# A change to a kernel

A Trainium2 kernel in Tile. Each change is traced through the code before it is run; then its result is given, and at the end why.

## The inputs

From the reference program:

~~~python
D_MODEL = 1024
BATCH = 1
SEQ = 512
DEPTH = 1
D_MIX = 2 * D_MODEL
D_CONV = D_MIX // 2
D_LRU = D_MIX - D_CONV
CONV_GROUPS = 8
LRU_HEADS = 8
LRU_HEAD_DIM = D_LRU // LRU_HEADS
CONV_KERNEL = 31
SHORT_CONV = 4
LRU_C = 8.0
D_IN = 3 * D_CONV + 2 * D_LRU
EPS = 1e-6
N_META = 16
GRID_W = 64
Q_BLOCK = 128
ROPE_THETA = 10000.0
MLA_HEADS = 4
Q_LORA = 256
KV_LORA = 128
NOPE_DIM = 128
ROPE_DIM = 64
V_DIM = 128
QK_DIM = NOPE_DIM + ROPE_DIM
GQA_HEADS = 4
GQA_KV_HEADS = 2
GQA_DIM = 128
AXIAL_HALF = GQA_DIM // 2
MLA_WIDTH = MLA_HEADS * V_DIM
GQA_WIDTH = GQA_HEADS * GQA_DIM
MIX_WIDTH = MLA_WIDTH + GQA_WIDTH
IN_SPLITS = (Q_LORA, KV_LORA, ROPE_DIM, GQA_HEADS * GQA_DIM, GQA_KV_HEADS * GQA_DIM, GQA_KV_HEADS * GQA_DIM)
IN_COLS = sum(IN_SPLITS)
IN_OFFSETS = tuple(int(o) for o in np.cumsum(IN_SPLITS)[:-1])
N_EXPERTS = 32
TOP_K = 4
D_FF = D_MODEL
SWIGLU_LIMIT = 7.0
SWIGLU_ALPHA = 1.702
RMS_EPS = 1e-6
LN_EPS = 1e-5
DEEPNORM_ALPHA = (2.0 * DEPTH) ** 0.25
def setup_inputs(seed=0):
    out = dict(first_inputs(seed))
    for name, value in second_inputs(seed + 1).items():
        if name != "x":
            out[name + "_2"] = value
    return out
def setup_inputs(seed=0):
    import zlib
    import numpy as np
    out = dict(_drawn_inputs(seed))
    spreads = {}
    factors = {'dw_b': 4.444,
     'cln_b': 6.888,
     'pw2_b': 3.803,
     'br': 8.0,
     'bi': 4.67,
     'g_q_a_2': 4.67,
     'g_q_gqa_2': 5.606,
     'g_k_gqa_2': 5.089,
     'b_router_2': 3.538,
     'b_gate_up_2': 8.0,
     'b_down_2': 6.41,
     'ln2_b_2': 2.853}
    for name, (base, spread) in spreads.items():
        noise = np.random.default_rng([zlib.crc32(name.encode()), seed]).standard_normal(out[name].shape)
        drawn = base * np.exp(spread * noise) if base else spread * noise
        out[name] = __import__('jax').numpy.asarray(drawn.astype(out[name].dtype))
    for name, factor in factors.items():
        out[name] = (out[name] * factor).astype(out[name].dtype)
    return out
~~~

## The kernel

This version passes the check below. Parts that the changes do not touch are left out, as marked.

~~~python
from contextlib import ExitStack
import numpy as np
import concourse.bass as bass
import concourse.tile as tile
from concourse import mybir
from concourse._compat import with_exitstack
F32 = mybir.dt.float32
F32R = mybir.dt.float32r
BF16 = mybir.dt.bfloat16
I32 = mybir.dt.int32
AF = mybir.ActivationFunctionType
OP = mybir.AluOpType
PSUM = bass.MemoryType.PSUM
DRAM = bass.MemoryType.DRAM
D = 1024
S = 512
NM = 16
NK = S + NM
HK = NK // 2
NE = 32
# ... lines 21 to 24 left out
POOL_CONV = (0, 2, 4)
POOL_TAPS = {7: 2}
PY = 8
POOL_LN = (0, 1)
BIG = 1024.0
# ... lines 30 to 35 stand in the diff
    inv = (f(10000.0) ** (-np.arange(0, 64, 2, dtype=f) / f(64))).astype(f)
    pos = np.concatenate([np.arange(NM, NK), np.arange(NM)]).astype(f)
    t = np.arange(S)
    row = np.concatenate([t // 64, np.full(NM, -1)]).astype(f)
    col = np.concatenate([t % 64, np.arange(NM)]).astype(f)
    def block(p):
        ang = (p[None, :] * inv[:, None]).astype(f)
# ... lines 43 to 47 left out
    rope = np.stack([np.concatenate([cm, cm]), np.concatenate([sm, sm]),
# ... lines 49 to 51 left out
    sq = np.zeros((128, 5, 128), f)
    sq[:, 0] = np.eye(128, dtype=f)
    sq[p, 1, swap] = 1.0
    sq[:, 2] = (p[:, None] < p[None, :])
    sq[:, 3] = p[None, :] + f(BIG)
    sq[:, 4, 0] = p
    sq[:, 4, 1:33] = np.arange(32)[None, :]
# ... lines 59 to 65 stand in the diff
        self.parts = [(pools, f"wpart{i}") for i in range(2)]
        self.todo, self.raw, self.part = [], [], []
        self.aside = 0
    def add(self, *loads, split=True, n=2048, pieces=1):
        self.todo.append((loads, split, n, pieces))
    def issue(self):
        if not self.todo:
            return
        loads, split, n, pieces = self.todo.pop(0)
        pool, tag = slot = self.slots.pop(0)
        t = pool.tile([128, 2048], F32, tag=tag, name="wraw", bufs=1)
        for view, src in loads:
# ... lines 78 to 82 left out
    def split(self):
        t, s, n, pieces, slot = self.raw.pop(0)
        if not s:
            self.part.append((t, slot))
            return
        self.slots.append(slot)
        pool, tag = slot = self.parts.pop(0)
        self.parts.append(slot)
        hi = pool.tile([128, 2048], F32R, tag=tag + "h", name="whi", bufs=1)
        lo = pool.tile([128, 2048], F32R, tag=tag + "l", name="wlo", bufs=1)
        self.part.append((hi, lo))
        def piece(i):
            c = slice(n * i // pieces, n * (i + 1) // pieces)
            self.nc.scalar.copy(out=hi[:, c], in_=t[:, c])
            cut = c.stop - min(self.aside, c.stop - c.start)
            for eng, c_ in ((self.nc.vector, slice(c.start, cut)), (self.nc.gpsimd, slice(cut, c.stop))):
                if c_.start < c_.stop:
                    eng.tensor_tensor(out=lo[:, c_], in0=t[:, c_], in1=hi[:, c_].bitcast(F32), op=OP.subtract)
            if i == pieces - 1:
                self.issue()
        piece(0)
        self.rest = [lambda i=i: piece(i) for i in range(1, pieces)]
    def release(self, slot):
        self.slots.append(slot)
# ... lines 107 to 112 stand in the diff
        return self.part.pop(0)
@with_exitstack
def block_kernel(ctx, tc, A, out, dbg=None, upto=99):
    nc = tc.nc
    pe, dve, act, pool, sp = nc.tensor, nc.vector, nc.scalar, nc.gpsimd, nc.sync
# ... lines 118 to 121 left out
    const = ctx.enter_context(tc.tile_pool(name="const", bufs=1))
    ps = ctx.enter_context(tc.tile_pool(name="ps", bufs=1, space=PSUM))
    dram = ctx.enter_context(tc.tile_pool(name="dram", bufs=1, space=DRAM))
# ... lines 125 to 129 left out
    def pss(name="pss"):
        return ps.tile([128, 2, 512], F32, tag="s", name=name, bufs=2)
# ... lines 132 to 140 left out
    def split(pl, src, shape, tag, bufs=None, hi_engine=None):
        hi = pl.tile(shape, F32R, tag=tag + "h", name=tag + "h", bufs=bufs)
        lo = pl.tile(shape, F32R, tag=tag + "l", name=tag + "l", bufs=bufs)
        split_to(hi, lo, src)
        return hi, lo
    def split_to(hi, lo, src):
        act.copy(out=hi, in_=src)
        dve.tensor_tensor(out=lo, in0=src, in1=hi.bitcast(F32), op=OP.subtract)
    def bcast(v, pl, tag, bufs=None):
# ... lines 150 to 153 left out
    W = Weights(nc, wp, [(wp, f"wraw{i}") for i in range(RAW)])
# ... lines 155 to 158 left out
    def kn(k, n):
        return lambda t: t[:, :k * n].rearrange("p (k n) -> p k n", k=k)
# ... lines 161 to 212 left out
    NI = ni
    PLACES = [(p, k) for p, its_ in enumerate(PASSES) for k in range(len(its_))]
    PASS_OF = [p for p, _ in PLACES]
# ... lines 216 to 223 left out
        return u
    def add_pass(p, of):
        for _, e, g, q_ in passes(p):
            def src(e=e, g=g, q_=q_):
# ... lines 228 to 234 stand in the diff
    pB = st.enter_context(tc.tile_pool(name="pB", bufs=1))
    px = pX.enter_context(tc.tile_pool(name="px", bufs=1))
    R = px.tile([128, 3, 128], F32, name="R")
    R3 = pB.tile([128, 128], F32, tag="hm", name="R3")
    pool.memset(R, 0.0)
    pool.memset(R3, 0.0)
    x_in = A["x"][0]
    xt = [px.tile([128, D], F32, name=f"x{i}") for i in range(4)]
    for i in range(4):
        sp.dma_start(out=xt[i], in_=x_in[128 * i:128 * i + 128, :])
# ... lines 245 to 253 left out
    sq5 = const.tile([128, 5, 128], F32, name="sq5")
# ... lines 255 to 271 left out
    ones = const.tile([128, 128], F32, name="ones")
    dve.memset(ones, 1.0)
    nT = px.tile([128, 8, S], F32, name="nT")
    ss = const.tile([128, 64], F32, name="ss")
    for i in range(4):
        junk = px.tile([128, D], F32, tag="junk", name="junk", bufs=2)
# ... lines 278 to 284 stand in the diff
        act.copy(out=C[:, i, :], in_=pt[:, 0:128])
    def rows_3():
        row_load(3, 8, A["g_q_a_2"][0].rearrange("(r p) -> r p", p=128))
        for r0, name in ((10, "g_kv_a_2"), (11, "g_q_gqa_2"), (12, "g_k_gqa_2")):
            row_load(3, r0, A[name])
        for r0, name in ((13, "g_o_mla_2"), (17, "g_o_gqa_2"), (21, "ln1_g_2"), (29, "ln1_b_2")):
            row_load(3, r0, A[name][0].rearrange("(r p) -> r p", p=128))
    def col(c0, n=1, t=0):
        return C[:, t, c0:c0 + n]
    norm_g, mod_b, dw_b, cln_g, cln_b = col(0, 8), col(8, 24), col(32, 8), col(40, 8), col(48, 8)
    pw2_b, sc_b, br, bi, lam, sc_w = col(56, 8), col(64, 8), col(72, 8), col(80, 8), col(88, 8), col(96, 32)
    g_q_a, g_kv_a, g_q_g, g_k_g = col(8, 2, 3), col(10, 1, 3), col(11, 1, 3), col(12, 1, 3)
    g_o, l1gc, l1bc = col(13, 8, 3), col(21, 8, 3), col(29, 8, 3)
# ... lines 298 to 304 stand in the diff
    act.activation(out=ca, in_=ptc[:, 0:8], func=AF.Silu)
    macc = px.tile([128, 2048], F32, name="macc")
    def mod_add(k, c0, c1):
        if k == 0:
# ... lines 309 to 316 left out
    for k in range(8):
        pt = psa("ptx")
        for i in range(4):
            pe.transpose(pt[:, 128 * i:128 * i + 128], xt[i][:, 128 * k:128 * k + 128], ident)
        act.copy(out=nT[:, k, :], in_=pt)
    for i in range(3):
        columns(i)
    for q_ in range(4):
        mod_add(7, 512 * q_, 512 * q_ + 512)
    W.ahead(1)
    for hf in range(2):
# ... lines 328 to 331 left out
        for a in range(2):
            dst = (sB, sA)[hf][:, 4 * a:4 * a + 4]
# ... lines 334 to 356 left out
    pY = stY.enter_context(tc.tile_pool(name="pY", bufs=1, side="right"))
# ... lines 358 to 385 left out
    def proj(o, w, m, xs, nk, n):
        (wh, wl) = w
        wv = [t[:, :nk * n].rearrange("p (k n) -> p k n", k=nk) for t in (wh, wl)]
        for k in range(nk):
            mm3(o, [t[:, k, 128 * m:128 * m + 128] for t in wv], [t[:, k, :] for t in xs], k == 0, k == nk - 1)
    acc = pY.tile([128, 8, NK], F32, tag="acc", name="acc")[:, :, 0:S]
# ... lines 392 to 439 left out
    for c in range(8):
# ... lines 441 to 446 left out
        wv = [k8(t) for t in w]
# ... lines 448 to 485 left out
    def gate_weights():
        t, slot = W.get(0)
# ... lines 488 to 492 left out
    def lru_gates(p):
        wri = gw.pop(0)
        for c in (2 * p, 2 * p + 1):
            pr, pi = psa("pr"), psa("pi")
            mm3(pr, [t[:, 128 * (c % 2):128 * (c % 2) + 128] for t in wri], xsp[c], True, True)
            mm3(pi, [t[:, 256 + 128 * (c % 2):384 + 128 * (c % 2)] for t in wri], xsp[c], True, True)
            ix = ixs[c] = vv("ixs")[:, 0:S]
# ... lines 500 to 522 left out
        wg, slot = W.get(0)
# ... lines 524 to 534 left out
    def silu_proj(dst, i, mid=None, beside=None):
# ... lines 536 to 553 left out
    def means():
        pmu = pss("pmu")[:, 0, :]
        rest = [acc[:, c, :] for c in range(8) if c not in summed]
        for t in [csum] + rest:
            pe.matmul(pmu, ones, t, start=t is csum, stop=t is rest[-1])
        for c in range(8):
            dve.scalar_tensor_tensor(out=acc[:, c, :], in0=pmu, scalar=1.0 / D, in1=acc[:, c, :], op0=OP.mult,
                                     op1=OP.subtract)
            sq = vv("sqt")[:, 0:S]
# ... lines 563 to 573 left out
        for q_ in range(2):
# ... lines 575 to 589 left out
    yc = pY.tile([128, 8, NK], F32, tag="acc", name="yc")[:, :, 0:S]
    def yparts(u):
        ys = []
        for n in (2 * u, 2 * u + 1):
            src = yc[:, n, :] if n < 8 else ylru[:, n - 8, :]
# ... lines 595 to 597 left out
    for i in range(4):
        w = W.get(1)
        pps = [psa("pp"), psa("pp")]
        wv = [t.rearrange("p (k n) -> p k n", k=8) for t in w]
# ... lines 602 to 620 left out
    pg = pss("pg")
# ... lines 622 to 633 left out
        for q_ in range(2):
# ... lines 635 to 674 left out
    for slot in extra:
# ... lines 676 to 679 left out
    hT = [pY.tile([128, 8, NK], F32R, tag=t, name=n) for t, n in (("acc", "hTh"), ("ylru", "hTl"))]
# ... lines 681 to 692 left out
        for q_ in range(2):
# ... lines 694 to 709 left out
    def h_T(i):
        for a in range(2):
            pt = psa("pth")
# ... lines 713 to 715 left out
    def meta_T():
        pt = psa("pthm")
# ... lines 718 to 730 left out
    def vg_products(i):
        m = 128 if i < 4 else NM
        pv = psa("pvg")
        wv = [t.rearrange("p (k n) -> p k n", k=8) for t in wvg]
# ... lines 735 to 745 left out
    scr = pB.tile([128, 8, S], F32, tag="hl", name="scr").rearrange("p a b -> p (a b)")
    rope = scr[:, 0:4 * NK].rearrange("p (t n) -> p t n", t=4)
    pool.dma_start(out=rope, in_=A["t_rope"])
    free = [scr[:, NK * n:NK * n + NK] for n in range(4, 7)]
    def take():
# ... lines 751 to 757 stand in the diff
    def w2(t):
        return t.rearrange("p (a n) -> p a n", a=2)
    def zproj(w, n, cols, meta):
        wv = [t[:, :8 * n].rearrange("p (k n) -> p k n", k=8) for t in w]
        if meta:
            o = pss("pz")
            def half(q_):
                for k in range(8):
                    mm3(o[:, q_, 0:HK], [cols(t[:, k, :]) for t in wv],
                        [t[:, k, HK * q_:HK * q_ + HK] for t in hT], k == 0, k == 7)
            return o, half
        o = psa("pz")
        for k in range(8):
            mm3(o, [cols(t[:, k, :]) for t in wv], [t[:, k, 0:S] for t in hT], k == 0, k == 7)
# ... lines 772 to 778 stand in the diff
            m = 128 if i < 4 else NM
            pe.matmul(dst[0:m, i:i + 1], sq[:, 128 * i:128 * i + m], ones[:, 0:1], start=True, stop=True)
    def swapped(parts, n):
        if n == S:
            o = psa("psw")
            pe.matmul(o, permr, parts[0], start=True, stop=False)
# ... lines 785 to 787 left out
        for q_ in range(2):
# ... lines 789 to 814 left out
        dve.tensor_tensor(out=w2(zc[:, 0:NK]), in0=w2(zc[:, 0:NK]), in1=wide(o), op=OP.mult)
    def stat_rsqrt(c0, sums):
        for lo_, hi_, m in ((0, 4, 128), (4, 5, NM)):
            d0, d1 = [t.rearrange("p (i c) -> p i c", c=8)[:, :, c0:c0 + 1] for t in
# ... lines 819 to 826 stand in the diff
        dve.reciprocal(out=t, in_=t)
        dve.tensor_scalar(out=t, in0=t, scalar1=k, scalar2=None, op0=OP.mult)
        dve.tensor_scalar(out=qsn[:, c, :], in0=t, scalar1=-1.0, scalar2=None, op0=OP.mult)
    def taken(src, n, gain, scale):
        t = take()
        act.activation(out=shp(t, n), in_=src, func=AF.Copy, scale=gain)
        if scale is None:
            return t
        sq = take()
# ... lines 836 to 849 left out
    def g_kg(g):
        o, half = zproj(unit(g), 256, cslice(128 * g), True)
        half(0)
        half(1)
        t, sq = taken(wide(o), NK, g_k_g, R128)
# ... lines 855 to 865 left out
    def g_kv():
        wz[0] = W.get(0)
        o, half = zproj(wz[0], 256, cslice(0), True)
# ... lines 869 to 871 left out
        t, sq = taken(wide(o), NK, g_kv_a, R128)
# ... lines 873 to 880 left out
    def g_kpe():
        o, half = zproj(unit(1), 256, cslice(128), True)
# ... lines 883 to 892 left out
    def g_qa(m):
        o = zproj(unit(m), 256, cslice(128 * m), False)
        t, sq = taken(o, S, g_q_a[:, m:m + 1], 1.0 / 16)
# ... lines 896 to 905 left out
    def g_qg(hd):
        o = zproj(unit(hd % 2), 256, cslice(128 * (hd % 2)), False)
        t, sq = taken(o, S, g_q_g, R128)
# ... lines 909 to 952 left out
        for q_ in range(2):
            mm3(pk[:, q_, 0:HK], [t[:, 256 * hd:256 * hd + 128] for t in wkv],
                [t[:, HK * q_:HK * q_ + HK] for t in kvn[0]], True, True)
        kn_[hd] = [pG.tile([128, NK], F32R, tag=f"kgp{hd % 2}{t}", name="kn") for t in "hl"]
        act.copy(out=w2(kn_[hd][0]), in_=wide(pk))
        dve.tensor_tensor(out=w2(kn_[hd][1]), in0=wide(pk), in1=w2(kn_[hd][0]).bitcast(F32), op=OP.subtract)
    P = {}
    def scores(hd, i):
        if hd >= 4:
            parts, sc = [(qgp[hd - 4], kgp[(hd - 4) // 2], 0, 128)], hd - 2
        else:
            b0 = 64 * (hd % 2)
            parts, sc = [(qn_[hd], kn_[hd], 0, 128), (qr[hd // 2], kr[0], b0, b0 + 64)], 1
        s_ = pss("psc")
        for q_ in range(2):
# ... lines 968 to 971 left out
        mx = const.tile([128, 4], F32, tag="mx", name="mx", bufs=4)
        pp = p1.tile([128, NK], F32, tag="P", name="P", bufs=8)
# ... lines 974 to 977 left out
        P[hd, i] = pp
# ... lines 979 to 981 left out
    def divide():
        pp, mx = late.pop(0)
        dve.reciprocal(out=mx[:, 3:4], in_=mx[:, 2:3])
        pool.tensor_scalar(out=pp, in0=pp, scalar1=mx[:, 3:4], scalar2=0.0, op0=OP.mult, op1=OP.add)
    def probs_T(hd, kt):
        m = 128 if kt < 4 else NM
        pt = psa("ptp")
# ... lines 989 to 991 left out
        act.copy(out=hi, in_=pt[0:m])
        return lambda: dve.tensor_tensor(out=lo, in0=pt[0:m], in1=hi.bitcast(F32), op=OP.subtract)
    o2 = pB.tile([128, 2, S], F32, tag="hm", name="o2")
# ... lines 995 to 1002 left out
    def weighed(hd):
# ... lines 1004 to 1009 left out
        sq = o2[:, g, :] if hd % 4 == 0 else pPs[0].tile([128, S], F32, tag="osq", name="osq", bufs=2)
# ... lines 1011 to 1018 left out
    def g_first(pair):
        if pair == 0:
# ... lines 1021 to 1023 left out
            pPs.append(st1.enter_context(tc.tile_pool(name="pP", bufs=1, side="right")))
# ... lines 1025 to 1040 left out
    sums = psa("sums")
# ... lines 1042 to 1050 left out
    for s_, hd in enumerate(heads):
        for kt in range(5):
            if s_ == 7 and late:
                divide()
            rest = probs_T(hd, kt)
# ... lines 1056 to 1087 left out
    h1_d = dram.tile([S, D], F32, name="h1_d")
    acc_d = dram.tile([S, D], F32, name="acc_d")
    pK = ctx.enter_context(tc.tile_pool(name="pK", bufs=1, side="right"))
# ... lines 1091 to 1094 left out
        sp.dma_start(out=hr[:, i, :], in_=h_d[128 * i:128 * i + 128, :])
    rw = pC.tile([128, 8, NE], F32, name="rw")
    sp.dma_start(out=rw, in_=A["w_router_2"][0].rearrange("(k p) e -> p k e", p=128))
    rb = pC.tile([128, NE], F32, name="rb")
    v_ = A["b_router_2"]
    sp.dma_start(out=rb, in_=bass.AP(tensor=v_.tensor, offset=v_.offset, ap=[[0, 128], [1, NE]]))
    W.parts.insert(0, (pK, "wpart2"))
    W.slots += [(pK, f"wraw{RAW + i}") for i in range(RAWK)]
# ... lines 1103 to 1108 stand in the diff
        t = t[:, 0:D + 512]
        lin = t[:, 0:D].rearrange("p (n two) -> p n two", two=2)[:, :, 1]
        dve.tensor_scalar(out=lin, in0=lin, scalar1=1.0, scalar2=None, op0=OP.add)
        act.copy(out=bias_p, in_=t)
        for r in (32, 96):
            dve.tensor_tensor(out=bias_p[r:r + 32], in0=t[r:r + 32], in1=bias_p[r:r + 32].bitcast(F32), op=OP.subtract)
        W.release(slot)
    def add_bias(o, se, g, b=bias_p):
# ... lines 1117 to 1123 left out
    selr = pK.tile([128, NE], F32R, name="selr")
    act.copy(out=selr, in_=sq5[:, 4, 33:65])
    aux = pK.tile([128, 5, 4, NE], BF16, name="aux")
# ... lines 1127 to 1163 left out
    def logits_T(i):
        pt = pss("pth1")
# ... lines 1166 to 1191 left out
    for hf in range(2):
# ... lines 1193 to 1195 left out
        for i in range(4):
            pa, pb = psa("pwa"), psa("pwb")
# ... lines 1198 to 1243 left out
    gf = pK.tile([128, 4, NE], F32, name="gf")
    def gates():
        dve.tensor_tensor(out=gate, in0=ex, in1=sel, op=OP.mult)
        dve.tensor_reduce(out=gs, in_=gate, axis=mybir.AxisListType.X, op=OP.add)
        dve.reciprocal(out=gs, in_=gs)
        dve.scalar_tensor_tensor(out=gf, in0=gate, scalar=1.0 / ALPHA,
# ... lines 1250 to 1257 stand in the diff
    def rows_at(oh, cols, c0=0, c1=5):
        pi_ = psa("pidx")
        for i in range(4):
            pe.matmul(pi_[:, c0:c1], oh[:, i, :], cols(i)[:, c0:c1], start=(i == 0), stop=(i == 3))
# ... lines 1262 to 1275 stand in the diff
        dve.scalar_tensor_tensor(out=gt, in0=pi_[:, 2:3], scalar=pi_[:, 3:4], in1=pi_[:, 4:5], op0=OP.add, op1=OP.add)
        return gt
    oh_ = onehot(posb[:, :, 0:1])
    first = rows_of(rows_at(oh_, lambda i: aux[:, :, i, 0], 0, 2))
    cnt = pK.tile([128, NE], F32, name="cnt")
    dve.tensor_copy(out=cnt, in_=pp_[:, 4 * NE:5 * NE])
# ... lines 1282 to 1288 left out
    AHEAD = 2
    stM = ExitStack()
    pM = stM.enter_context(tc.tile_pool(name="pM2", bufs=1))
    SIG7 = float(1.0 / (1.0 + np.exp(-1.702 * 7.0)))
    def pick(onehot_e, kt):
        pk = pM.tile([128, 512], F32, tag="xi", name="pk")
# ... lines 1295 to 1307 left out
    def transposed(xg, a):
        pt = psa("pxt")
        for k in range(4):
            pe.transpose(pt[:, 128 * k:128 * k + 128], xg[:, 512 * a + 128 * k:512 * a + 128 * k + 128], ident)
        return slice(4 * a, 4 * a + 4), pt.rearrange("p (k n) -> p k n", k=4)
    def swiglu(pg, ac, a=2):
        v2 = pg.rearrange("p a (n two) -> p a n two", two=2)
        sg = pM.tile([128, 2, 256], F32, tag="sg", name="sg", bufs=2)[:, 0:a]
        lp = pM.tile([128, 2, 256], F32, tag="lp", name="lp", bufs=2)[:, 0:a]
        act.activation(out=sg, in_=v2[:, :, :, 0], func=AF.Sigmoid, scale=1.702)
        dve.tensor_scalar(out=lp, in0=v2[:, :, :, 1], scalar1=-6.0, scalar2=8.0, op0=OP.max, op1=OP.min)
# ... lines 1319 to 1327 stand in the diff
            pe.transpose(pt[:, 128 * j:128 * j + 128], ac[:, 256 * c + 128 * j:256 * c + 128 * j + 128], ident)
        return pt[:, 0:256].rearrange("p (k n) -> p k n", k=2)
    def into(parts, k, src):
        split_to(*[t[:, k, :] for t in parts], src)
    pmr = pK.tile([128, NE], F32, name="pmr")
    pm_i = pK.tile([1, NE], I32, name="pm_i")
# ... lines 1334 to 1366 stand in the diff
        yield
        pc = psa("pcol")
# ... lines 1369 to 1375 stand in the diff
        yield
        pp2 = psa("pperm")
        pe.matmul(pp2[:, 0:NE], sq5[0:NE, 4, 65:66].to_broadcast([NE, 128]), Pk[0:NE], start=True, stop=True)
        pe.matmul(pp2[:, NE:2 * NE], pcol[0:NE, 1:2].to_broadcast([NE, 128]), Pk[0:NE], start=True, stop=True)
# ... lines 1380 to 1382 left out
        pg = pp2[:, 256:384].rearrange("p (i e) -> p i e", i=4)
        dve.tensor_copy(out=aux[:, 2], in_=pg)
        dve.tensor_tensor(out=gf, in0=pg, in1=aux[:, 2], op=OP.subtract)
        dve.tensor_copy(out=aux[:, 3], in_=gf)
        dve.tensor_tensor(out=gf, in0=gf, in1=aux[:, 3], op=OP.subtract)
        dve.tensor_copy(out=aux[:, 4], in_=gf)
# ... lines 1389 to 1409 stand in the diff
        xi = pM.tile([128, 2, NX, NE], BF16, tag="xi", name="xi")
        kk_ = sq5[:, 4, 1:1 + NX].unsqueeze(2).to_broadcast([128, NX, NE])
        def ebc(a):
            return a.unsqueeze(1).to_broadcast([128, NX, NE])
        yield
        dve.tensor_tensor(out=xi[:, 0], in0=ebc(off), in1=kk_, op=OP.is_le)
# ... lines 1416 to 1421 left out
        yield
        dve.tensor_tensor(out=xi[:, 1], in0=xi[:, 0], in1=ebc(sq5[:, 4, 1:1 + NE]), op=OP.mult)
        yield
        dve.tensor_reduce(out=xs4[:, 1], in_=xi[:, 1], axis=mybir.AxisListType.X, op=OP.add)
        yield
        dve.tensor_tensor(out=xi[:, 1], in0=xi[:, 0], in1=ebc(pmr), op=OP.mult)
# ... lines 1428 to 1442 stand in the diff
        dve.tensor_copy(out=xrow[:, 0], in_=xs4[:, 1])
        dve.tensor_copy(out=xrow[:, 1], in_=xs4[:, 3])
# ... lines 1445 to 1450 stand in the diff
        if k:
# ... lines 1452 to 1465 stand in the diff
                dve.scalar_tensor_tensor(out=it["tk"][:, i:i + 1], in0=it["pi"][:, 0:1], scalar=S - 128 * i + BIG,
                                         in1=it["pi"][:, 1:2], op0=OP.add, op1=OP.add)
        if n > 1:
            it["gt"] = gates_of(it["pi"])
    def late_gates(n):
        it = its[n]
# ... lines 1472 to 1482 stand in the diff
        for g in range(2):
            for k in range(8):
                it["parts"][g, k] = [t[:, k, :] for t in xp]
# ... lines 1486 to 1497 stand in the diff
            at, to = it["at"], 2 * c
        else:
            if k == 0 and c % 2 == 0:
                it["at"] = x_tile() if c else [pM.tile([128, 8, 128], F32R, tag=t, name=t) for t in ("ath", "atl")]
            at, to = its[n - k]["at"], 4 * k + 2 * (c % 2)
        into(at, slice(to, to + 2), it["pa"].pop(c))
        for j in range(2):
            it["parts"][2, 2 * c + j] = [t[:, to + j, :] for t in at]
# ... lines 1506 to 1515 stand in the diff
            add_bias([it["acc"][g][:, c, :] for c in range(2)], it["se"], g)
        for k in range(2):
            sh, sl_ = it["parts"][g, 2 * q_ + k]
            last = q_ == 3 and k == 1
            for l, r, end in ((sh, wh, False), (sh, wl, False), (sl_, wh, last)):
# ... lines 1521 to 1526 left out
        before, midst = {j: [] for j in range(15)}, {j: [] for j in range(15)}
# ... lines 1528 to 1574 left out
    def of(e, known={}):
# ... lines 1576 to 1580 left out
    def further_tiles():
# ... lines 1582 to 1584 left out
        with tc.For_i(0, total, 1) as it:
            with tc.manual_schedule():
                xr = pM.tile([128, 3], F32, tag="xr", name="xr")
                for k in range(3):
                    sp.dma_start(out=xr[:, k:k + 1], in_=x_d[:, k, bass.ds(it, 1)])
                ei = pM.tile([1, 1], I32, tag="ei", name="ei")
                sp.dma_start(out=ei, in_=xi_d[:, bass.ds(it, 1)])
                er = sp.value_load(ei[0:1, 0:1], min_val=0, max_val=NE - 1)
                gu = w_gu[bass.ds(er, 1)].rearrange("a k n -> (a k) n")
                dn = w_dn[bass.ds(er, 1)].rearrange("a k n -> (a k) n")
                oe = pM.tile([128, NE], F32, tag="oe", name="oe", bufs=2)
                dve.tensor_scalar(out=oe, in0=sq5[:, 4, 1:1 + NE], scalar1=xr[:, 0:1], scalar2=None, op0=OP.is_equal)
                place_, cols_ = pick(oe, xr[:, 1:2])
                pi_ = rows_at(onehot(place_), cols_)
                (ix, xg), gt = rows_of(pi_), gates_of(pi_)
                oer = pM.tile([128, 1], F32, tag="oel", name="oel")
                dve.tensor_scalar(out=oer, in0=sq5[:, 4, 65:66], scalar1=xr[:, 2:3], scalar2=None, op0=OP.is_equal)
                se = oer.to_broadcast([128, 128])
                xT = pM.tile([128, 8, 128], F32R, tag="xTh", name="xTf", bufs=2).bitcast(F32)
# ... lines 1604 to 1609 left out
                for g, (w, src) in enumerate(((gu[:, 0:D], xT), (gu[:, D:], xT), (dn, aT))):
# ... lines 1611 to 1621 left out
                    if g < 2:
                        ac = pM.tile([128, 512], F32, tag="ac", name="ac", bufs=2)
                        for c in range(2):
                            swiglu(p_[c].unsqueeze(1), ac[:, 256 * c:256 * c + 256], 1)
                        for c in range(2):
                            act.copy(out=aT[:, 4 * g + 2 * c:4 * g + 2 * c + 2, :], in_=act_T(ac, c))
                    else:
                        for c in range(2):
                            act.activation(out=y[:, 512 * c:512 * c + 512], in_=p_[c], func=AF.Copy, scale=gt)
# ... lines 1631 to 1636 stand in the diff
    place(1)
    fetch(1)
    its[0] = {"oh": oh_, "cols": lambda i: aux[:, :, i, 0], "ix": first[0], "xg": first[1],
              "se": selr[:, 0:1].to_broadcast([128, 128]), "acc": {}, "ac": {}, "pa": {}, "parts": {}}
    gather(1)
    ordering, lists = order(), further()
# ... lines 1643 to 1648 left out
    for p in range(NE):
        before, midst = beside(p)
        for j, e, g, q_ in passes(p):
# ... lines 1652 to 1671 left out
            ahead = AHEAD - (p == NE - 1 and j >= 10)
            w = W.get(ahead - 1)
            if e in PAIRS:
                a, b = PASSES[e]
                products(a, g, q_, w, lambda: None)
                run(midst[j])
# ... lines 1678 to 1684 stand in the diff
                    for n in range(STATIC, NE):
                        add_pass(n, of)
            elif p > 1:
                next(lists, None)
    it = its.pop(NI - 1)
# ... lines 1690 to 1695 left out
        dve.scalar_tensor_tensor(out=ys[1][:, sl_], in0=it["acc"][2][:, c, :], scalar=it["gt"],
                                 in1=ys[0][:, sl_].bitcast(F32), op0=OP.mult, op1=OP.subtract)
# ... lines 1698 to 1759 left out
~~~

## The check

Each version is built for the chip and then run in the instruction-level simulator with its race detector on. The run must end, and the outputs must be finite and agree with the reference within bounds. A version can fail by a data race, a semaphore race, a deadlock, NaN or inf, wrong values, a read of memory that it has not written, or a refusal by the build. The simulator fills memory that was never written with NaN and refuses most reads of bytes that still belong to an earlier tile. Tile gives a tile its slot at its first write; tiles of one tag take their slots in the order in which the code first writes them, while other ready work may be reordered; a deadlock over slots is found when the kernel is built.

## Change 1, to the kernel above

~~~diff
--- before.py
+++ after.py
@@ -30,6 +30,7 @@
 NROW = 4 * S
 STATIC = 2
 PAIRS = (12, 22)
+SMALL = (2, 3, 5, 6, 8, 9, 11, 13, 14, 16, 18, 19, 21, 23, 24, 26, 28, 29)
 DR_V, DR_LX, DR_G, DR_S, DR_0 = 8, 2, 1, 6, 3
 def _tables():
     f = np.float32
@@ -59,7 +60,13 @@
     sq[:, 4, 33:65] = (p[:, None] % 32 == np.arange(32)[None, :])
     sq[:, 4, 65] = p % 32
     sq[:, 4, 66:70] = (p[:, None] // 32 == np.arange(4)[None, :])
-    return {"t_rope": np.ascontiguousarray(rope.astype(f)), "t_sq": sq}
+    moe = np.zeros((128, 65), f)
+    large = [q_ for q_ in range(STATIC, NE) if q_ not in PAIRS and q_ not in SMALL]
+    for r, q_ in enumerate([*PAIRS, *large, *SMALL, *range(STATIC)]):
+        moe[:, q_] = r
+        moe[:, 32 + q_] = 256 if q_ in PAIRS else 64 if q_ in SMALL else 128
+    moe[:, 64] = p >= 64
+    return {"t_rope": np.ascontiguousarray(rope.astype(f)), "t_sq": sq, "t_moe": moe}
 class Weights:
     def __init__(self, nc, pools, slots):
         self.nc, self.slots = nc, list(slots)
@@ -107,6 +114,11 @@
         self.issue()
     def ahead(self, n):
         while len(self.part) < n and self.raw:
+            self.split()
+    def beyond(self, n):
+        while self.raw and len(self.part) < n:
+            if self.raw[0][1] and sum(not isinstance(b, tuple) for _, b in self.part) > 1:
+                break
             self.split()
     def get(self, ahead=1):
         self.ahead(1 + ahead)
@@ -228,7 +240,7 @@
                 w = of(e)[g == 2]
                 w = w if g == 2 else w[:, 1024 * g:1024 * g + 1024]
                 return w[256 * q_:256 * q_ + 256, :].rearrange("(k p) n -> p k n", p=128)
-            W.add((kn(2, 1024), src))
+            W.add((kn(2, 1024), src), split=e not in SMALL)
     for p in range(STATIC):
         add_pass(p, lambda e: (w_gu[e], w_dn[e]))
     stA, pX, st = ExitStack(), ExitStack(), ExitStack()
@@ -278,7 +290,7 @@
         act.activation(out=junk, in_=xt[i], func=AF.Square, accum_out=ss[:, i:i + 1])
     act.activation(out=ss[:, 4:8], in_=ss[:, 0:4], func=AF.Sqrt, scale=1.0 / D, bias=eps[:, 0:1])
     dve.reciprocal(out=ss[:, 8:12], in_=ss[:, 4:8])
-    C = const.tile([128, 4, 128], F32, name="C")
+    C = pB.tile([128, 4, 128], F32, name="C")
     def columns(i):
         pt = psa("ptr")
         pe.transpose(pt[:, 0:128], R3 if i == 3 else R[:, i, :], ident)
@@ -298,7 +310,7 @@
     def dw_col(j, c):
         n = 8 * j + c
         return C[:, 1 + n // 128, n % 128:n % 128 + 1]
-    V = const.tile([128, 12, 8], F32, name="V")
+    V = pB.tile([128, 12, 8], F32, name="V")
     ca, sA, sB, cvec, ncvec = V[:, 0], V[:, 1], V[:, 2], V[:, 3], V[:, 4]
     ptc = psa("ptc")
     pe.transpose(ptc[:, 0:8], Rc, ident[0:8, 0:8])
@@ -751,7 +763,7 @@
         return free.pop(0)
     def give(*ts):
         free.extend(ts)
-    permr = const.tile([128, 128], F32R, name="permr")
+    permr = pB.tile([128, 128], F32R, name="permr")
     act.copy(out=permr, in_=sq5[:, 1, :])
     def wide(p):
         return p[:, :, 0:HK]
@@ -772,7 +784,7 @@
         return o
     def cslice(c0):
         return lambda t: t[:, c0:c0 + 128]
-    stat = const.tile([128, 2, 40], F32, name="stat")
+    stat = pB.tile([128, 2, 40], F32, name="stat")
     pool.memset(stat, 1.0)
     def colsum(dst, sq, ntile):
         for i in range(ntile):
@@ -819,8 +831,8 @@
                       (stat[0:m, 0, 8 * lo_:8 * hi_], stat[0:m, 1, 8 * lo_:8 * hi_])]
             act.activation(out=d0, in_=sums[0:m, lo_:hi_].unsqueeze(2), func=AF.Sqrt, bias=eps[0:m, 0:1])
             dve.reciprocal(out=d1, in_=d0)
-    qst = const.tile([128, 6, 4], F32, name="qst")
-    qsn = const.tile([128, 6, 4], F32, name="qsn")
+    qst = pB.tile([128, 6, 4], F32, name="qst")
+    qsn = pB.tile([128, 6, 4], F32, name="qsn")
     def q_scale(src, c, k):
         t = qst[:, c, :]
         act.activation(out=t, in_=src, func=AF.Sqrt, bias=eps[:, 0:1])
@@ -1103,6 +1115,8 @@
     W.prefetch()
     l1b = bcast(A["ln1_b_2"], pC, "l1b")
     xg2 = [pK.tile([128, D], F32, name=f"xg{i}") for i in range(2)]
+    moe = pK.tile([128, 65], F32, name="moe")
+    sp.dma_start(out=moe, in_=A["t_moe"])
     bias_p = pK.tile([128, D + 512], F32R, name="bias_p")
     def biases():
         t, slot = W.get(0)
@@ -1250,8 +1264,14 @@
                                  in1=gs.unsqueeze(2).to_broadcast([128, 4, NE]), op0=OP.mult, op1=OP.mult)
     iotab = sq5[:, 3, :]
     nsl = [0]
-    def onehot(place):
+    def onehot(place, small=False):
         oh = pK.tile([128, 4, 128], BF16, tag="oh", name="oh", bufs=2)
+        if small:
+            dims = [128, 4, 2, 64]
+            dve.tensor_tensor(out=oh.rearrange("p i (h n) -> p i h n", h=2),
+                              in0=iotab[:, 0:64].unsqueeze(1).unsqueeze(1).to_broadcast(dims),
+                              in1=place.unsqueeze(3).to_broadcast(dims), op=OP.is_equal)
+            return oh
         dve.tensor_tensor(out=oh, in0=iotab.unsqueeze(1).to_broadcast([128, 4, 128]),
                           in1=place.to_broadcast([128, 4, 128]), op=OP.is_equal)
         return oh
@@ -1262,14 +1282,21 @@
         pi2 = pK.tile([128, 5], F32, tag="pi2", name="pi2", bufs=4)
         dve.tensor_copy(out=pi2[:, c0:c1], in_=pi_[:, c0:c1])
         return pi2
-    def rows_of(pi_):
+    def halves(t):
+        return t.rearrange("s (h n) -> (s h) n", h=2)
+    def rows_of(pi_, small=False):
         ix = pK.tile([128, 1], I32, tag="ix", name="ix", bufs=6)
-        dve.scalar_tensor_tensor(out=ix, in0=pi_[:, 0:1], scalar=float(S), in1=pi_[:, 1:2], op0=OP.add, op1=OP.add)
+        to = pK.tile([128, 1], F32, tag="tok", name="tok", bufs=2) if small else ix
+        dve.scalar_tensor_tensor(out=to, in0=pi_[:, 0:1], scalar=float(S), in1=pi_[:, 1:2], op0=OP.add, op1=OP.add)
         xg = xg2[nsl[0] % 2]
         nsl[0] += 1
-        pool.indirect_dma_start(out=xg, out_offset=None, in_=h1_d[:, :],
+        src, n = h1_d[:, :], S
+        if small:
+            dve.tensor_scalar(out=ix, in0=to, scalar1=2.0, scalar2=moe[:, 64:65], op0=OP.mult, op1=OP.add)
+            xg, src, n = xg[:, 0:512], halves(src), 2 * S
+        pool.indirect_dma_start(out=xg, out_offset=None, in_=src,
                                 in_offset=bass.IndirectOffsetOnAxis(ap=ix, axis=0),
-                                bounds_check=S - 1, oob_is_err=False)
+                                bounds_check=n - 1, oob_is_err=False)
         return ix, xg
     def gates_of(pi_):
         gt = pK.tile([128, 1], F32, tag="gt", name="gt", bufs=6)
@@ -1319,9 +1346,10 @@
         dve.scalar_tensor_tensor(out=lp, in0=v2[:, :, :, 0], scalar=7.0, in1=lp, op0=OP.min, op1=OP.mult)
         dve.scalar_tensor_tensor(out=ac.rearrange("p (a n) -> p a n", a=a), in0=sg, scalar=SIG7, in1=lp,
                                  op0=OP.min, op1=OP.mult)
-    def scatter(y, ix):
-        pool.indirect_dma_start(out=acc_d[:, :], out_offset=bass.IndirectOffsetOnAxis(ap=ix, axis=0),
-                                in_=y, in_offset=None, bounds_check=S - 1, oob_is_err=False, compute_op=OP.add)
+    def scatter(y, ix, small=False):
+        dst, n = (halves(acc_d[:, :]), 2 * S) if small else (acc_d[:, :], S)
+        pool.indirect_dma_start(out=dst, out_offset=bass.IndirectOffsetOnAxis(ap=ix, axis=0),
+                                in_=y, in_offset=None, bounds_check=n - 1, oob_is_err=False, compute_op=OP.add)
     def act_T(ac, c):
         pt = psa("pat")
         for j in range(2):
@@ -1334,33 +1362,23 @@
     def order():
         io = sq5[:, 4, 1:1 + NE]
         wk = pM.tile([128, 1024], F32, tag="y", name="wk")
-        key, o1, o2, pr, inc, r, t = [wk[:, NE * j:NE * j + NE] for j in range(7)]
-        mx = wk[:, 7 * NE:7 * NE + 2]
+        key, r = [wk[:, NE * j:NE * j + NE] for j in range(2)]
         pcol = wk[:, 7 * NE + 2:7 * NE + 4]
         Pk, Pb, pT = wk[:, 256:288], wk[:, 288:416], wk[:, 512:768]
         rows = wk[:, 768:1024]
+        gt_ = pM.tile([128, NE, NE], BF16, tag="xi", name="gt_")
         pt = psa("pord")
         pe.transpose(pt[:, 0:128], posb.rearrange("p i e -> p (i e)"), ident)
         pe.transpose(pt[:, 128:256], gf.rearrange("p i e -> p (i e)"), ident)
         dve.scalar_tensor_tensor(out=key, in0=cnt, scalar=float(NE), in1=io, op0=OP.mult, op1=OP.subtract)
-        dve.memset(key[:, 0:STATIC], -float(NE))
-        yield
-        dve.tensor_reduce(out=mx[:, 0:1], in_=key, axis=mybir.AxisListType.X, op=OP.max)
-        dve.tensor_scalar(out=o1, in0=key, scalar1=mx[:, 0:1], scalar2=None, op0=OP.is_equal)
-        dve.scalar_tensor_tensor(out=key, in0=o1, scalar=-65536.0, in1=key, op0=OP.mult, op1=OP.add)
-        dve.tensor_reduce(out=mx[:, 1:2], in_=key, axis=mybir.AxisListType.X, op=OP.max)
-        dve.tensor_scalar(out=o2, in0=key, scalar1=mx[:, 1:2], scalar2=None, op0=OP.is_equal)
+        for e in range(STATIC):
+            dve.memset(key[:, e:e + 1], -float(NE * (e + 1)))
+        yield
+        dve.tensor_tensor(out=gt_, in0=key.unsqueeze(1).to_broadcast([128, NE, NE]),
+                          in1=key.unsqueeze(2).to_broadcast([128, NE, NE]), op=OP.is_gt)
         act.copy(out=pT, in_=pt[:, 0:256])
         yield
-        dve.tensor_tensor(out=pr, in0=o1, in1=o2, op=OP.add)
-        dve.tensor_tensor_scan(out=inc, data0=ones[:, 0:NE], data1=pr, initial=0.0, op0=OP.mult, op1=OP.add)
-        dve.tensor_tensor(out=r, in0=io, in1=inc, op=OP.subtract)
-        for P in PAIRS:
-            dve.scalar_tensor_tensor(out=r, in0=r, scalar=float(P), in1=r, op0=OP.is_ge, op1=OP.add)
-        dve.tensor_tensor(out=t, in0=r, in1=pr, op=OP.mult)
-        dve.tensor_tensor(out=r, in0=r, in1=t, op=OP.subtract)
-        for P, o in zip(PAIRS, (o1, o2)):
-            dve.scalar_tensor_tensor(out=r, in0=o, scalar=float(P), in1=r, op0=OP.mult, op1=OP.add)
+        dve.tensor_reduce(out=r, in_=gt_, axis=mybir.AxisListType.X, op=OP.add)
         for j, row in enumerate((r, cnt)):
             dve.tensor_copy(out=rows[0:1, 128 * j:128 * j + 128].rearrange("p (i e) -> p i e", i=4),
                      in_=row[0:1].unsqueeze(1).to_broadcast([1, 4, NE]))
@@ -1369,7 +1387,7 @@
         for j in range(2):
             pe.matmul(pc[:, j:j + 1], rows[0:1, 128 * j:128 * j + 128], ones[0:1, 0:1], start=True, stop=True)
         dve.tensor_copy(out=pcol, in_=pc[:, 0:2])
-        dve.tensor_scalar(out=Pk, in0=io, scalar1=pcol[:, 0:1], scalar2=None, op0=OP.is_equal)
+        dve.tensor_scalar(out=Pk, in0=moe[:, 0:NE], scalar1=pcol[:, 0:1], scalar2=None, op0=OP.is_equal)
         dve.tensor_tensor(out=Pb.rearrange("p (i e) -> p i e", i=4), in0=Pk.unsqueeze(1).to_broadcast([128, 4, NE]),
                           in1=sq5[:, 4, 66:70].unsqueeze(2).to_broadcast([128, 4, NE]), op=OP.mult)
         dve.tensor_copy(out=selr, in_=Pk)
@@ -1389,21 +1407,20 @@
         dve.tensor_copy(out=pm_i, in_=pp2[0:1, 0:NE])
         dve.tensor_copy(out=pmr, in_=pp2[:, 0:NE])
         dve.tensor_copy(out=cnt, in_=pp2[:, NE:2 * NE])
-    NX = 16
-    xs4 = pK.tile([128, 4, NX], F32, name="xs4")
-    xt_i = pK.tile([1, 2 * NX], I32, name="xt_i")
+    NX = 32
+    xs4 = pM.tile([128, 4, NX], F32, name="xs4")
+    xt_i = pM.tile([1, 2 * NX], I32, name="xt_i")
     x_d = dram.tile([128, 3, NX], F32, name="x_d")
     xi_d = dram.tile([1, NX], I32, name="xi_d")
     def further():
         one = ones[:, 0:NE]
         xw = pM.tile([128, 4, NE], F32, name="xw")
         xrow = pM.tile([128, 3, NX], F32, name="xrow")
-        nx, inc, off = xw[:, 0], xw[:, 1], xw[:, 2]
-        dve.tensor_scalar(out=nx, in0=cnt, scalar1=128.0, scalar2=None, op0=OP.is_gt)
-        for lim in (256.0, 384.0):
-            dve.scalar_tensor_tensor(out=nx, in0=cnt, scalar=lim, in1=nx, op0=OP.is_gt, op1=OP.add)
-        two = slice(PAIRS[0], PAIRS[1] + 1, PAIRS[1] - PAIRS[0])
-        dve.tensor_scalar(out=nx[:, two], in0=nx[:, two], scalar1=-1.0, scalar2=0.0, op0=OP.add, op1=OP.max)
+        nx, inc, off, rest = xw[:, 0], xw[:, 1], xw[:, 2], xw[:, 3]
+        dve.tensor_tensor(out=rest, in0=cnt, in1=moe[:, NE:2 * NE], op=OP.subtract)
+        dve.tensor_scalar(out=nx, in0=rest, scalar1=0.0, scalar2=None, op0=OP.is_gt)
+        for lim in (128.0, 256.0, 384.0):
+            dve.scalar_tensor_tensor(out=nx, in0=rest, scalar=lim, in1=nx, op0=OP.is_gt, op1=OP.add)
         dve.tensor_tensor_scan(out=inc, data0=one, data1=nx, initial=0.0, op0=OP.mult, op1=OP.add)
         dve.tensor_tensor(out=off, in0=inc, in1=nx, op=OP.subtract)
         yield
@@ -1428,15 +1445,16 @@
         yield
         dve.tensor_reduce(out=xrow[:, 2], in_=xi[:, 1], axis=mybir.AxisListType.X, op=OP.add)
         yield
-        dve.tensor_scalar(out=off[:, two], in0=off[:, two], scalar1=1.0, scalar2=None, op0=OP.subtract)
+        dve.scalar_tensor_tensor(out=off, in0=off, scalar=128.0, in1=moe[:, NE:2 * NE], op0=OP.mult, op1=OP.subtract)
         dve.tensor_tensor(out=xi[:, 1], in0=xi[:, 0], in1=ebc(off), op=OP.mult)
         yield
         dve.tensor_reduce(out=xs4[:, 2], in_=xi[:, 1], axis=mybir.AxisListType.X, op=OP.add)
         yield
-        dve.tensor_tensor(out=xs4[:, 3], in0=sq5[:, 4, 1:1 + NX], in1=xs4[:, 2], op=OP.subtract)
-        dve.tensor_scalar(out=xs4[:, 3], in0=xs4[:, 3], scalar1=1.0 - 8.0, scalar2=None, op0=OP.add)
+        dve.scalar_tensor_tensor(out=xs4[:, 3], in0=sq5[:, 4, 1:1 + NX], scalar=128.0, in1=xs4[:, 2], op0=OP.mult,
+                                 op1=OP.subtract)
+        dve.tensor_scalar(out=xs4[:, 3], in0=xs4[:, 3], scalar1=-8 * 128.0, scalar2=None, op0=OP.add)
         dve.tensor_tensor(out=xs4[:, 3], in0=xs4[:, 3], in1=xs4[:, 0], op=OP.mult)
-        dve.tensor_scalar(out=xs4[:, 3], in0=xs4[:, 3], scalar1=128.0, scalar2=8 * 128.0, op0=OP.mult, op1=OP.add)
+        dve.tensor_scalar(out=xs4[:, 3], in0=xs4[:, 3], scalar1=8 * 128.0, scalar2=None, op0=OP.add)
         yield
         dve.tensor_copy(out=xt_i[:, 0:NX], in_=xrow[0:1, 2])
         dve.tensor_copy(out=xt_i[:, NX:NX + 1], in_=inc[0:1, NE - 1:NE])
@@ -1445,6 +1463,8 @@
         pool.dma_start(out=x_d, in_=xrow)
         pool.dma_start(out=xi_d, in_=xt_i[:, 0:NX])
     its = {}
+    def small(n):
+        return PASS_OF[n] in SMALL
     def place(n):
         p, k = PLACES[n]
         pl = posb[:, :, p:p + 1]
@@ -1452,14 +1472,14 @@
             pl2 = pM.tile([128, 4], F32, tag="pl2", name="pl2", bufs=2)
             dve.tensor_scalar(out=pl2, in0=posb[:, :, p], scalar1=128.0, scalar2=None, op0=OP.subtract)
             pl = pl2.unsqueeze(2)
-        its[n] = {"oh": onehot(pl), "cols": lambda i: aux[:, :, i, p], "se": selr[:, p:p + 1].to_broadcast([128, 128]),
+        its[n] = {"oh": onehot(pl, small(n)), "cols": lambda i: aux[:, :, i, p], "se": selr[:, p:p + 1].to_broadcast([128, 128]),
                   "acc": {}, "ac": {}, "pa": {}, "parts": {}}
     def fetch(n):
         it = its[n]
         it["pi"] = rows_at(it["oh"], it["cols"], 0, 5 if n > 1 else 2)
     def gather(n):
         it = its[n]
-        it["ix"], it["xg"] = rows_of(it["pi"])
+        it["ix"], it["xg"] = rows_of(it["pi"], small(n))
         if n == NI - 1:
             it["tk"] = pK.tile([128, 4], F32, name="tk")
             for i in range(4):
@@ -1472,11 +1492,20 @@
         it["gt"] = gates_of(rows_at(it["oh"], it["cols"], 2, 5))
     def xpose(n):
         it = its[n]
-        it["pt"] = [transposed(it["xg"], a) for a in range(2)]
+        it["pt"] = [transposed(it["xg"], a) for a in range(1 if small(n) else 2)]
     def x_tile(n=9):
         return xT_[n] if n < 2 else [pM.tile([128, 8, 128], F32R, tag=t, name=t, bufs=2) for t in ("xTh", "xTl")]
     def xparts(n):
         it = its[n]
+        if small(n):
+            xp = pM.tile([128, 4, 128], F32, tag="xTh", name="xTs", bufs=2)
+            act.copy(out=xp, in_=it["pt"][0][1])
+            it["sh"] = sh[n % 2]
+            dve.tensor_copy(out=it["sh"][:, 64:128], in_=it["se"][:, 0:64])
+            for g in range(2):
+                for k in range(8):
+                    it["parts"][g, k] = xp[:, k % 4, 64 * (k // 4):64 * (k // 4) + 64]
+            return
         xp = x_tile(n)
         for pt in it["pt"]:
             into(xp, *pt)
@@ -1486,12 +1515,25 @@
     def glu(n, g):
         it = its[n]
         it["ac"][g] = pM.tile([128, 512], F32, tag="ac", name="ac", bufs=2)
-        swiglu(it["acc"][g], it["ac"][g])
+        if small(n):
+            swiglu(it["acc"][g][:, 0:1, :], it["ac"][g][:, 0:256], 1)
+        else:
+            swiglu(it["acc"][g], it["ac"][g])
     def at_T(n, c):
         it = its[n]
+        if small(n) and c % 2:
+            return
         it["pa"][c] = act_T(it["ac"][c // 2], c % 2)
     def at_parts(n, c):
         it, k = its[n], PLACES[n][1]
+        if small(n):
+            if c == 0:
+                it["at"] = pM.tile([128, 4, 128], F32, tag="ath", name="ats")
+            if c % 2 == 0:
+                act.copy(out=it["at"][:, c:c + 2, :], in_=it["pa"].pop(c))
+                for r in range(4):
+                    it["parts"][2, 2 * c + r] = it["at"][:, c + r % 2, 64 * (r // 2):64 * (r // 2) + 64]
+            return
         if PASS_OF[n] not in PAIRS:
             if c == 0:
                 it["at"] = [pM.tile([128, 8, 128], F32R, tag=t, name=t) for t in ("ath", "atl")]
@@ -1506,10 +1548,32 @@
     def finish(n):
         it = its.pop(n)
         y = pM.tile([128, D], F32, tag="y", name="y")
+        if small(n):
+            act.activation(out=y[:, 0:512], in_=it["acc"][2][:, 0, :], func=AF.Copy, scale=it["gt"])
+            scatter(y[:, 0:512], it["ix"], True)
+            return
         act.activation(out=y.rearrange("p (a n) -> p a n", a=2), in_=it["acc"][2], func=AF.Copy, scale=it["gt"])
         scatter(y, it["ix"])
+    def small_products(n, g, q_, w, half):
+        it, (t, slot) = its[n], w
+        wv = t.rearrange("p (k n) -> p k n", k=2)
+        if q_ == 0:
+            it["acc"][g] = pss("pg")
+            for c in range(2):
+                r, b0 = (slice(64 * g, 64 * g + 64), 512 * c) if g < 2 else (slice(64 * c, 64 * c + 64), D)
+                pe.matmul(it["acc"][g][:, 0, :], it["sh"][r, 64 - 64 * c:192 - 64 * c], bias_p[r, b0:b0 + 512],
+                          start=c == 0, stop=False)
+        for k in range(2):
+            for c in range(2):
+                pe.matmul(it["acc"][g][64 * c:64 * c + 64, 0, :], it["parts"][g, 2 * q_ + k], wv[:, k, 512 * c:512 * c + 512],
+                          start=False, stop=q_ == 3 and k == 1)
+            if k == 0:
+                half()
+        W.release(slot)
     def products(n, g, q_, w, half):
         it = its[n]
+        if small(n):
+            return small_products(n, g, q_, w, half)
         wh, wl = [t.rearrange("p (k n) -> p k n", k=2) for t in w]
         if q_ == 0:
             it["acc"][g] = pss("pg")
@@ -1631,6 +1695,9 @@
                 scatter(y, ix)
         msch.enter_context(tc.manual_schedule())
     xT_ = [[pM.tile([128, 8, 128], F32R, tag=t, name=t, bufs=2) for t in ("xTh", "xTl")] for _ in range(2)]
+    sh = [pM.tile([128, 192], F32R, name=f"sh{i}") for i in range(2)]
+    for t in sh:
+        pool.memset(t.bitcast(F32), 0.0)
     W.slots += [(pM, f"wraw{RAW + RAWK + i}") for i in range(RAWX)]
     W.prefetch()
     W.aside = 640
@@ -1678,7 +1745,10 @@
                 products(b, g, q_, w, lambda: None)
             else:
                 products(PASSES[e][0], g, q_, w, lambda: run(midst[j]))
-            W.ahead(ahead)
+            if ahead > 1:
+                W.beyond(3)
+            else:
+                W.ahead(ahead)
             if p == 0:
                 next(ordering, None)
                 if j == 8:
~~~

### Trace

1. Hunks in order.
- `SMALL`: 18 passes. `t_moe` is [128,65]: rank per place, capacity per place, and a `p >= 64` column.
- `beyond`: new lookahead over `self.raw` and `self.part`. `add_pass`: SMALL units are queued unsplit.
- `C`, `V`, `permr`, `stat`, `qst`, `qsn` move from `const` to `pB`.
- `moe` is a new `pK` tile, loaded on `sp`.
- `onehot`, `rows_of`, `scatter`: small variants over `halves` ([1024,512]), new tag `tok`.
- `order`: rank by `is_gt` into `gt_` (tag `xi`); `Pk` is compared with `moe[:, 0:NE]`.
- `NX` 16 to 32; `xs4`, `xt_i` move to `pM`; `further` uses capacities.
- `place`, `gather`, `xpose`, `xparts`, `glu`, `at_T`, `at_parts`, `finish`: small branches on tags `xTh`, `ath`, `y`.
- `small_products`: F32R bias matmuls and fp32 half-partition matmuls into a `pss` tile.
- `sh`: two F32R [128,192] tiles, zeroed on `pool`.
- Main loop: `W.beyond(3)`.

2. Moved tiles. Does anything read them after `pB` closes? The printed users (`col`, `taken`, `swapped`, `stat_rsqrt`, `q_scale`) all stand before the expert section. Where `st` closes, and where `l1gc`, `l1bc` and `g_o` are read, is left out. The space totals cannot be formed.

3. Ranks. `large` has 30 − 2 − 18 = 10 places, so PAIRS take ranks 0-1, large 2-11, SMALL 12-29, STATIC 30-31. `key = 32·cnt − e` is distinct for e ≥ 2 and at least −31; static keys are −32 and −64. `gt_[a,b] = key[b] > key[a]`, summed over b, is the rank: expert 0 gets 30, expert 1 gets 31, matching `moe[:,0]=30` and `moe[:,1]=31`. `Pk[e,q] = (moe[q]==r[e])` is a permutation. Values 0/1 are exact in bf16.

4. Tag `xi`. `gt_` is written and reduced inside `order`, stepped before the loop and at `p == 0`; `xi` of `further` is written at `p > 1`. The single slot is released between them. `xi` grows to 2·32·32·2 = 4096 bytes, and `sq5[:, 4, 1:1 + NX]` is columns 1:33, the written `arange(32)`. Extra tiles per place are ceil((cnt−cap)/128). Their number is at most 32 + 2048/128 in theory, but capacity totals 512 + 1536 + 1152 = 3200 against 2048 rows, and the largest experts get the largest places, so 32 entries suffice for these inputs.

5. Offsets in `further`. `off` becomes 128·off − cap. Entry k gets 128k − (128·off − cap) = cap + 128(k − off): cap 64 gives 64, then 192. The −1024, mask, +1024 sequence leaves 1024 for unused entries, as before. How `pick` uses the value is left out; the unit (rows) is unchanged.

6. Small gather. `place` is [128,4,1]; `unsqueeze(3)` broadcasts to [128,4,2,64], so slots n and 64+n select the same token. `ix = 2·to + (p ≥ 64)`: token 5 gives row 10 on partition n and row 11 on partition 64+n. An empty slot has `to = S` = 512, so `ix` is 1024 or 1025, above `bounds_check` 1023, and is skipped. The two scalars are one immediate and one fp32 pointer. Skipped partitions keep earlier bytes of `xg2`, as in the unsplit gather; valid scatter indices are unique. `NI − 1` lies in pass 31, not SMALL, so `tk` is untouched.

7. Contraction index. The transposed block k holds, at column 64h+n, feature 512h + 128k + p. `parts[g,k] = xp[:, k%4, 64(k//4):+64]` is feature chunk k: k=5 gives 512+128. Unit q_ supplies weight rows 256q_+128k, chunk 2q_+k. Consistent.

8. Activation index. Partition 64c+n holds columns 512c.. of gate-up half g, so activation 512g + 256c + j. `act_T(ac[g], 0)` transposes the written `0:256`. For c=2 (g=1), r=3: `at[:, 3, 64:128]` is 512 + 256 + 128, chunk 7 = 2·2+3. For c=0, r=1: chunk 1. The down output at partition 64c+n is half c, matching `ix`. `gt` is duplicated through the duplicated one-hot.

9. Bias. `sh` holds `se` in columns 64:128 and zeros elsewhere. c=0 reads `64:192`, so outputs 0-63 get the bias; c=1 reads `0:128`, so outputs 64-127 get it. Rows 0:64 or 64:128 pair hi and lo by the `(32, 96)` loop. The layout in `add_bias` is left out; sizes agree, since D+512 = 1536 is the tile width. For g<2 both matmuls use one row tile.

10. Down bias, g=2. `r = slice(64*c, 64*c+64)`: c=0 contracts over partitions 0-63, c=1 over 64-127. These are two different row tiles, issued back to back on `pe`, both writing `acc[g][:, 0, :]`, one bank, all four quadrants, 512 columns. Does anything order them? The Trainium skill, PSUM — Partial Sum Buffer, states that different row tiles may not access the same bank at once, that software must synchronise them, and that such writes were measured to collide. The Trainium skill, TensorE: Matmul & The Clock Gate, states that matmuls in distinct row groups run concurrently, though they start and end in program order. No semaphore or other instruction stands between the two in the loop `for c in range(2)`, and Tile gives two TensorE instructions queue order only. This is a bank conflict, at the first small pass (pass 2, g=2, q_=0). The omitted `add_bias` takes two outputs `[:, c, :]`, which are separate banks, so it does not clear this case.

11. Neighbours. After the g=0 biases (row tile 0-63) come full-row matmuls, which share rows with them; the two column halves write disjoint quadrants, which is allowed. The written-bits hold: `start` on c=0 covers all 128 partitions and 512 columns, everything later adds.

12. `sh` legality. It is zeroed through an F32 view and read as an F32R matmul operand; whether the build demands an F32R writer, the Trainium skill does not say. All 192 columns are written before the first read. Reuse of `sh[n % 2]` is ordered by Tile's tracking.

13. `W`. Unsplit entries are `(t, slot)` with a tuple slot, which `beyond` skips in its count; it stops splitting once two split parts wait. `W.release(slot)` follows the last read in `small_products`. The deciding parts of the `beside` schedule are left out.

14. Weighing. Indices, ranks and accumulation bits close. The one fault shown by printed lines is step 10, present on every schedule because the two matmuls are adjacent. A refusal over space or the F32R writer would come earlier but is not established. The forecast is a PSUM bank conflict reported as a race.

Verdict before the run: it fails with a data race (chance of passing: 30 in 100).

### Result

The version failed with a data race.

~~~text
PsumBankConflict: PSUM bank conflict (core 0): PE WRITE(pg_6607) and the earlier PE WRITE(pg_6607) both use PSUM bank 6, partitions 0-31, and nothing orders them: the earlier instruction is PE instruction #3643 and engine PE is only synchronized with PE instructions through #3622. PSUM collision: two Tensor Engine matmuls from different row tiles (stationary operands at SBUF partitions 0 and 64, tiling mode 64x128) write the same PSUM bank quadrant (partitions 0-127 and 0-127) without ordering. The PE array runs different row tiles of one tiling mode concurrently; on trn2 this is NRT error 1004 (PSUM_COLLISION) at 4 or more fp32 columns per matmul and silently wrong sums at 1-2 columns.
Prior Instruction I-6608 :  PE Matmult out=[dt.float32@pg_6607_set:[[1024, 128], [1, 512]]] in=[dt.float32r@bias_p_5237_set+1024:[[1536, 64], [1, 512]], dt.float32r@sh0_5766_set+64:[[192, 64], [1, 128]]] start_tensor_calc=True stop_tensor_calc=False tile_size=(64, 128) tile_position=(0, 0) 
Current Instruction I-6609 :  PE Matmult out=[dt.float32@pg_6607_set:[[1024, 128], [1, 512]]] in=[dt.float32r@bias_p_5237_set+99328:[[1536, 64], [1, 512]], dt.float32r@sh0_5766_set+12288:[[192, 64], [1, 128]]] start_tensor_calc=False stop_tensor_calc=False tile_size=(64, 128) tile_position=(64, 0) 
~~~

## Trying a fix

Step 10: I-6608 and I-6609 are its g=2 bias pair, stationary rows 0 and 64, both writing 128 partitions of bank 6. A repair can keep each row tile to its own quadrants. Plain fp32 operands allow 64-column outputs and need no new tile.

~~~diff
--- before.py
+++ after.py
@@ -1562,6 +1562,10 @@
             for c in range(2):
                 r, b0 = (slice(64 * g, 64 * g + 64), 512 * c) if g < 2 else (slice(64 * c, 64 * c + 64), D)
-                pe.matmul(it["acc"][g][:, 0, :], it["sh"][r, 64 - 64 * c:192 - 64 * c], bias_p[r, b0:b0 + 512],
-                          start=c == 0, stop=False)
+                if g < 2:
+                    pe.matmul(it["acc"][g][:, 0, :], it["sh"][r, 64 - 64 * c:192 - 64 * c], bias_p[r, b0:b0 + 512],
+                              start=c == 0, stop=False)
+                else:
+                    pe.matmul(it["acc"][g][r, 0, :], it["sh"][r, 64:128].bitcast(F32),
+                              bias_p[r, b0:b0 + 512].bitcast(F32), start=True, stop=False)
         for k in range(2):
             for c in range(2):
~~~

Rows 0-63 now write only partitions 0-63 and rows 64-127 only 64-127, so no quadrant is shared. Each start clears its own two quadrants, and later products add. The selector and the hi and lo rows keep their values in fp32, and no space is added. The risks are the 64x64 tile position (64, 64), a second start in one bank, and faults in passes after the stop. A pass is likelier than not. Chance of passing: 70 in 100.

The patched version passed the check.

The run confirms that the build takes an fp32 tile at row 64, column 64, and that two starts in disjoint quadrants of one bank keep both bias sums within the bounds; the patched version was not run on a chip. The patch cures the fault: the shared quadrants are gone and no wait is added. It gives up F32R operands for the down bias. For `g < 2` both matmuls share one row tile, so no other printed place needs mending.

## Why change 1 failed

The rule that decides the case stands in the Trainium skill, PSUM — Partial Sum Buffer: two TensorE writes from different row tiles of one tiling mode must not meet in one bank and quadrant unless software orders them. Before the change these lines did not exist; the other expert passes go through `add_bias`, whose printed call passes outputs in separate banks. A chip would be harmed: that page reports error 1004 from 4 fp32 columns up (not run on a chip).

The trace in hindsight. Step 10 decided it. Step 4's capacity total of 3200 is right (2·256, 12·128, 18·64), and "32 entries suffice" holds by a count that the step did not make: an expert with n extra tiles has at least 65 + 128(n - 1) rows, which is at least 65n, so the 2048 rows give at most 31 extra tiles. Step 6 says "Skipped partitions keep earlier bytes of `xg2`, as in the unsplit gather"; no printed line fills `xg2` before the first gather, so what those bytes are is unshown rather than refuted. The build accepted the space and the F32-view memset of `sh` (steps 2, 12). Steps 2, 5, 9 and 13 rested on left-out lines, as does step 10's account of `add_bias` beyond its printed call. The patched version passed, so no second fault lay behind this one in the check. Step 11's point that column halves write disjoint quadrants is also what the patch rests on.

To carry over. When a change adds matmuls whose operands are sliced on the partition axis, list each one's start partition, tiling mode, output bank and output quadrants: two from different row tiles of one tiling mode that write the same bank and quadrant with nothing ordering them need a cure such as an ordering (a wait, for example), separate banks, disjoint quadrants, one row tile for both, or a single full-row matmul in their place.
